# Varying the matmul issue order inside the dense projection loop by weight unit

A Trainium2 kernel in raw Bass, reviewed for correctness before it was run.

## The reference

~~~python
import jax, jax.numpy as jnp
from jax import lax
import numpy as np
D_MODEL = 2048
BATCH = 1
SEQ = 512
DEPTH = 1
PLE_DIM = 256
D_CONV = D_MODEL // 2
CONV_K = 3
D_REC = D_MODEL // 2
HG_HEAD_DIM = 128
HG_HEADS = D_REC // HG_HEAD_DIM
HG_VDIM = D_REC // HG_HEADS
CHUNK = 64
EPS = 1e-6
LB_FLOOR = 1e-30
IN_SPLITS = [D_CONV, D_CONV, D_CONV, D_CONV,
             D_REC, D_REC, D_REC, D_REC,
             D_MODEL, D_MODEL]
IN_COLS = sum(IN_SPLITS)
def rmsnorm(x, g):
    xf = x.astype(jnp.float32)
    y = xf * lax.rsqrt(jnp.mean(xf * xf, axis=-1, keepdims=True) + EPS)
    return (y * g.astype(jnp.float32)).astype(x.dtype)
def causal_dwconv3(u, w):
    up = jnp.pad(u, ((0, 0), (CONV_K - 1, 0), (0, 0)))
    s = u.shape[1]
    return up[:, 0:s] * w[0] + up[:, 1:s + 1] * w[1] + up[:, 2:s + 2] * w[2]
def hgrn2_chunked(q, k, v, log_f):
    bn, sn, h, kd = q.shape
    vd = v.shape[-1]
    n = sn // CHUNK
    def to_chunks(t):
        return t.reshape(bn, n, CHUNK, h, t.shape[-1]).transpose(1, 0, 3, 2, 4)
    qc, kc, vc, fc = to_chunks(q), to_chunks(k), to_chunks(v), to_chunks(log_f)
    causal = jnp.tril(jnp.ones((CHUNK, CHUNK), dtype=bool))[:, :, None]
    causal_f = causal.astype(jnp.float32)
    def step(state, inp):
        qn, kn, vn, fn = inp
        b = jnp.cumsum(fn, axis=2)
        inter = jnp.einsum('bhtk,bhkv->bhtv', qn * jnp.exp(b), state)
        diff = b[:, :, :, None, :] - b[:, :, None, :, :]
        decay = jnp.exp(jnp.where(causal, diff, 0.0)) * causal_f
        a = jnp.einsum('bhtk,bhtsk,bhsk->bhts', qn, decay, kn)
        o = inter + jnp.einsum('bhts,bhsv->bhtv', a, vn)
        b_last = b[:, :, -1:, :]
        state = (jnp.exp(b_last[:, :, 0, :])[..., None] * state
                 + jnp.einsum('bhsk,bhsv->bhkv', kn * jnp.exp(b_last - b), vn))
        return state, o
    s0 = jnp.zeros((bn, h, kd, vd), jnp.float32)
    _, o = lax.scan(step, s0, (qc, kc, vc, fc))
    return o.transpose(1, 0, 3, 2, 4).reshape(bn, sn, h, vd)
def first_inputs(seed: int = 0) -> dict:
    key = jax.random.key(seed)
    ks = jax.random.split(key, 16)
    f32 = jnp.float32
    nrm = lambda k, shp: jax.random.normal(k, shp, f32)
    return {
        "x": nrm(ks[0], (BATCH, SEQ, D_MODEL)),
        "p": nrm(ks[1], (DEPTH, BATCH, SEQ, PLE_DIM)),
        "norm_mix_g": 1.0 + 0.02 * nrm(ks[2], (DEPTH, D_MODEL)),
        "w_in": nrm(ks[3], (DEPTH, D_MODEL, IN_COLS)) * D_MODEL ** -0.5,
        "conv_w": nrm(ks[4], (DEPTH, CONV_K, D_CONV)) * CONV_K ** -0.5,
        "lb_param": 0.1 * nrm(ks[5], (DEPTH, D_REC)),
        "hg_norm_g": 1.0 + 0.02 * nrm(ks[6], (DEPTH, D_REC)),
        "w_a_out": nrm(ks[7], (DEPTH, D_CONV, D_MODEL)) * D_CONV ** -0.5,
        "w_b_out": nrm(ks[8], (DEPTH, D_REC, D_MODEL)) * D_REC ** -0.5,
        "w_o": nrm(ks[9], (DEPTH, D_MODEL, D_MODEL)) * D_MODEL ** -0.5,
        "ple_norm_g": 1.0 + 0.02 * nrm(ks[10], (DEPTH, D_MODEL)),
        "w_ple_gate": nrm(ks[11], (DEPTH, D_MODEL, D_MODEL)) * D_MODEL ** -0.5,
        "w_ple_proj": nrm(ks[12], (DEPTH, PLE_DIM, D_MODEL)) * PLE_DIM ** -0.5,
        "final_norm_g": 1.0 + 0.02 * nrm(ks[13], (D_MODEL,)),
    }
def first_block(x, p, norm_mix_g, w_in, conv_w, lb_param, hg_norm_g, w_a_out, w_b_out,
              w_o, ple_norm_g, w_ple_gate, w_ple_proj, final_norm_g):
    dt = x.dtype
    bn, sn, _ = x.shape
    lb_sm = jax.nn.softmax(lb_param.astype(jnp.float32), axis=0)
    lb_all = jnp.cumsum(lb_sm, axis=0) - lb_sm[0]
    split_idx = [int(s) for s in np.cumsum(IN_SPLITS)[:-1]]
    for i in range(DEPTH):
        h = rmsnorm(x, norm_mix_g[i])
        u = h @ w_in[i]
        c_g, b_g, xa, za, q, fl, iv, og, ga, gb = jnp.split(u, split_idx, axis=-1)
        ya = b_g * causal_dwconv3(c_g * xa, conv_w[i]) * jax.nn.silu(za)
        lb = jnp.clip(lb_all[i], 0.0, 1.0 - 1e-6)
        flf = fl.astype(jnp.float32)
        log_f = jnp.logaddexp(jnp.log(jnp.maximum(lb, LB_FLOOR)),
                              jnp.log1p(-lb) + jax.nn.log_sigmoid(flf))
        kk = (1.0 - lb) * jax.nn.sigmoid(-flf)
        hshape = (bn, sn, HG_HEADS, HG_HEAD_DIM)
        o = hgrn2_chunked(jax.nn.silu(q.astype(jnp.float32)).reshape(hshape),
                          kk.reshape(hshape),
                          iv.astype(jnp.float32).reshape(bn, sn, HG_HEADS, HG_VDIM),
                          log_f.reshape(hshape))
        o = o * lax.rsqrt(jnp.mean(o * o, axis=-1, keepdims=True) + EPS)
        o = o.reshape(bn, sn, D_REC) * hg_norm_g[i].astype(jnp.float32)
        yb = o.astype(dt) * jax.nn.silu(og)
        m = jax.nn.sigmoid(ga) * (ya @ w_a_out[i]) + jax.nn.sigmoid(gb) * (yb @ w_b_out[i])
        x = x + m @ w_o[i]
        gate = jax.nn.sigmoid(rmsnorm(x, ple_norm_g[i]) @ w_ple_gate[i])
        x = x + gate * (p[i] @ w_ple_proj[i])
    return rmsnorm(x, final_norm_g)
ATTN_WIDTH = D_MODEL // 2
HEAD_DIM_ATTN = 128
N_HEADS_ATTN = ATTN_WIDTH // HEAD_DIM_ATTN
DILATION_PATTERNS = ((128, 1), (512, 4), (2048, 16))
RET_WIDTH = D_MODEL // 2
N_HEADS_RET = 4
RET_V_DIM = RET_WIDTH // N_HEADS_RET
RET_QK_DIM = RET_V_DIM // 2
RET_CHUNK = 128
MIX_WIDTH = ATTN_WIDTH + RET_WIDTH
IN_SPLIT_SIZES = (ATTN_WIDTH, ATTN_WIDTH, ATTN_WIDTH, ATTN_WIDTH,
                  N_HEADS_RET * RET_QK_DIM, N_HEADS_RET * RET_QK_DIM, RET_WIDTH, RET_WIDTH)
IN_PROJ_WIDTH = sum(IN_SPLIT_SIZES)
IN_SPLIT_IDX = tuple(int(i) for i in np.cumsum(IN_SPLIT_SIZES)[:-1])
NORM_EPS = 1e-6
MASK_VALUE = -1e30
def rms_norm(x, g):
    xf = x.astype(jnp.float32)
    y = xf * lax.rsqrt(jnp.mean(xf * xf, axis=-1, keepdims=True) + NORM_EPS)
    return (y * g.astype(jnp.float32)).astype(x.dtype)
def alibi_slopes(n_heads):
    return jnp.exp2(-8.0 * (jnp.arange(n_heads, dtype=jnp.float32) + 1.0) / n_heads)
def dilated_window_attention(q, k, v, window, dilation, slopes):
    b, s, h, e = q.shape
    radius = window // (2 * dilation)
    blk = radius
    sub_len = s // dilation
    n_blk = -(-sub_len // blk)
    pad_len = n_blk * blk
    def to_sub(t):
        return t.reshape(b, sub_len, dilation, h, e)
    qs = jnp.pad(to_sub(q), ((0, 0), (0, pad_len - sub_len), (0, 0), (0, 0), (0, 0)))
    qb = qs.reshape(b, n_blk, blk, dilation, h, e)
    def key_windows(t):
        tp = jnp.pad(to_sub(t), ((0, 0), (blk, blk + pad_len - sub_len), (0, 0), (0, 0), (0, 0)))
        tb = tp.reshape(b, n_blk + 2, blk, dilation, h, e)
        return jnp.concatenate([tb[:, :-2], tb[:, 1:-1], tb[:, 2:]], axis=2)
    kw = key_windows(k)
    vw = key_windows(v)
    scores = jnp.einsum('bnirhe,bnjrhe->bnrhij', qb, kw).astype(jnp.float32)
    i_idx = jnp.arange(blk)[:, None]
    j_idx = jnp.arange(3 * blk)[None, :]
    rel = j_idx - blk - i_idx
    key_pos = jnp.arange(n_blk)[:, None] * blk + jnp.arange(3 * blk)[None, :] - blk
    valid = (key_pos >= 0) & (key_pos < sub_len)
    mask = (jnp.abs(rel) <= radius)[None] & valid[:, None, :]
    dist = (jnp.abs(rel) * dilation).astype(jnp.float32)
    bias = -slopes[:, None, None] * dist[None]
    scores = jnp.where(mask[None, :, None, None], scores + bias[None, None, None], MASK_VALUE)
    m = jnp.max(scores, axis=-1, keepdims=True)
    p = jnp.exp(scores - m)
    den = jnp.sum(p, axis=-1)
    o = jnp.einsum('bnrhij,bnjrhe->bnirhe', p, vw.astype(jnp.float32))
    o = o / den.transpose(0, 1, 4, 2, 3)[..., None]
    lse = (m[..., 0] + jnp.log(den)).transpose(0, 1, 4, 2, 3)
    o = o.reshape(b, pad_len, dilation, h, e)[:, :sub_len].reshape(b, s, h, e)
    lse = lse.reshape(b, pad_len, dilation, h)[:, :sub_len].reshape(b, s, h)
    return o, lse
def dilated_attention_mixture(q, k, v):
    slopes = alibi_slopes(q.shape[2])
    outs, lses = [], []
    for window, dilation in DILATION_PATTERNS:
        o, lse = dilated_window_attention(q, k, v, window, dilation, slopes)
        outs.append(o)
        lses.append(lse)
    w = jax.nn.softmax(jnp.stack(lses, axis=0), axis=0)
    o = jnp.sum(w[..., None] * jnp.stack(outs, axis=0), axis=0)
    return o.astype(v.dtype)
def retention_one_direction(q, k, v, log_gamma):
    b, s, h, dk = q.shape
    dv = v.shape[-1]
    c = RET_CHUNK
    n = s // c
    def chunk(t):
        return t.reshape(b, n, c, h, t.shape[-1]).transpose(1, 0, 3, 2, 4)
    qc, kc, vc = chunk(q), chunk(k), chunk(v)
    idx = jnp.arange(c, dtype=jnp.float32)
    rel = idx[:, None] - idx[None, :]
    lg = log_gamma[:, None, None]
    decay = jnp.where(rel[None] >= 0, jnp.exp(jnp.maximum(rel, 0.0)[None] * lg), 0.0).astype(q.dtype)
    xi = jnp.exp((idx[None] + 1.0) * log_gamma[:, None]).astype(q.dtype)[..., None]
    zeta = jnp.exp((c - 1.0 - idx[None]) * log_gamma[:, None]).astype(q.dtype)[..., None]
    g_chunk = jnp.exp(c * log_gamma).astype(q.dtype)[:, None, None]
    def step(state, inp):
        qi, ki, vi = inp
        inner = jnp.einsum('bhid,bhjd->bhij', qi, ki) * decay
        o = jnp.einsum('bhij,bhje->bhie', inner, vi) + jnp.einsum('bhid,bhde->bhie', qi, state) * xi
        state = state * g_chunk + jnp.einsum('bhjd,bhje->bhde', ki * zeta, vi)
        return state, o
    state0 = jnp.zeros((b, h, dk, dv), dtype=q.dtype)
    _, oc = lax.scan(step, state0, (qc, kc, vc))
    return oc.transpose(1, 0, 3, 2, 4).reshape(b, s, h, dv)
def bidirectional_retention(q, k, v, decay_logit_f, decay_logit_b):
    lg_f = jax.nn.log_sigmoid(decay_logit_f.astype(jnp.float32))
    lg_b = jax.nn.log_sigmoid(decay_logit_b.astype(jnp.float32))
    o_f = retention_one_direction(q, k, v, lg_f)
    o_b = jnp.flip(retention_one_direction(jnp.flip(q, 1), jnp.flip(k, 1), jnp.flip(v, 1), lg_b), 1)
    o = (o_f + o_b).astype(jnp.float32)
    o = o * lax.rsqrt(jnp.mean(o * o, axis=-1, keepdims=True) + NORM_EPS)
    return o.astype(v.dtype)
def hybrid_layer(x, c_act, g, w_ada, b_ada, w_in, w_out, dec_f, dec_b):
    b, s, _ = x.shape
    mod = c_act @ w_ada + b_ada
    shift, scale, gate = jnp.split(mod, 3, axis=-1)
    h = rms_norm(x, g) * (1.0 + scale[:, None]) + shift[:, None]
    proj = jnp.einsum('bsd,df->bsf', h, w_in)
    q_a, k_a, v_a, z_a, q_r, k_r, v_r, z_r = jnp.split(proj, IN_SPLIT_IDX, axis=-1)
    q_a = q_a.reshape(b, s, N_HEADS_ATTN, HEAD_DIM_ATTN) * (HEAD_DIM_ATTN ** -0.5)
    k_a = k_a.reshape(b, s, N_HEADS_ATTN, HEAD_DIM_ATTN)
    v_a = v_a.reshape(b, s, N_HEADS_ATTN, HEAD_DIM_ATTN)
    y_a = dilated_attention_mixture(q_a, k_a, v_a).reshape(b, s, ATTN_WIDTH)
    q_r = q_r.reshape(b, s, N_HEADS_RET, RET_QK_DIM)
    k_r = k_r.reshape(b, s, N_HEADS_RET, RET_QK_DIM) * (RET_QK_DIM ** -0.5)
    v_r = v_r.reshape(b, s, N_HEADS_RET, RET_V_DIM)
    y_r = bidirectional_retention(q_r, k_r, v_r, dec_f, dec_b).reshape(b, s, RET_WIDTH)
    y = jnp.concatenate([y_a * jax.nn.silu(z_a), y_r * jax.nn.silu(z_r)], axis=-1)
    out = jnp.einsum('bsf,fd->bsd', y, w_out)
    return x + gate[:, None] * out
def second_inputs(seed: int = 0) -> dict:
    key = jax.random.key(seed)
    ks = jax.random.split(key, 10)
    f32 = jnp.float32
    x = jax.random.normal(ks[0], (BATCH, SEQ, D_MODEL), f32)
    c = jax.random.normal(ks[1], (BATCH, D_MODEL), f32)
    norm_gain = 1.0 + 0.02 * jax.random.normal(ks[2], (DEPTH, D_MODEL), f32)
    w_ada = 0.5 * D_MODEL ** -0.5 * jax.random.normal(ks[3], (DEPTH, D_MODEL, 3 * D_MODEL), f32)
    b_ada = 0.02 * jax.random.normal(ks[4], (DEPTH, 3 * D_MODEL), f32)
    w_in = D_MODEL ** -0.5 * jax.random.normal(ks[5], (DEPTH, D_MODEL, IN_PROJ_WIDTH), f32)
    w_out = MIX_WIDTH ** -0.5 * jax.random.normal(ks[6], (DEPTH, MIX_WIDTH, D_MODEL), f32)
    gamma = 1.0 - jnp.exp2(-5.0 - jnp.arange(N_HEADS_RET, dtype=f32))
    base_logit = jnp.log(gamma) - jnp.log1p(-gamma)
    ret_decay_logit_f = base_logit[None] + 0.1 * jax.random.normal(ks[7], (DEPTH, N_HEADS_RET), f32)
    ret_decay_logit_b = base_logit[None] + 0.1 * jax.random.normal(ks[8], (DEPTH, N_HEADS_RET), f32)
    final_gain = 1.0 + 0.02 * jax.random.normal(ks[9], (D_MODEL,), f32)
    return {"x": x, "c": c, "norm_gain": norm_gain, "w_ada": w_ada, "b_ada": b_ada,
            "w_in": w_in, "w_out": w_out, "ret_decay_logit_f": ret_decay_logit_f,
            "ret_decay_logit_b": ret_decay_logit_b, "final_gain": final_gain}
def second_block(x, c, norm_gain, w_ada, b_ada, w_in, w_out, ret_decay_logit_f, ret_decay_logit_b, final_gain):
    c_act = jax.nn.silu(c)
    h = x
    for layer in range(DEPTH):
        h = hybrid_layer(h, c_act, norm_gain[layer], w_ada[layer], b_ada[layer], w_in[layer],
                         w_out[layer], ret_decay_logit_f[layer], ret_decay_logit_b[layer])
    return rms_norm(h, final_gain)
def setup_inputs(seed=0):
    out = dict(first_inputs(seed))
    for name, value in second_inputs(seed + 1).items():
        if name != "x":
            out[name + "_2"] = value
    return out
def reference(
    x, p, norm_mix_g, w_in, conv_w, lb_param, hg_norm_g, w_a_out, w_b_out, w_o, ple_norm_g,
    w_ple_gate, w_ple_proj, final_norm_g, c_2, norm_gain_2, w_ada_2, b_ada_2, w_in_2, w_out_2,
    ret_decay_logit_f_2, ret_decay_logit_b_2, final_gain_2,
):
    x = first_block(
        x, p, norm_mix_g, w_in, conv_w, lb_param, hg_norm_g, w_a_out, w_b_out, w_o, ple_norm_g,
        w_ple_gate, w_ple_proj, final_norm_g,
    )
    return second_block(
        x, c_2, norm_gain_2, w_ada_2, b_ada_2, w_in_2, w_out_2, ret_decay_logit_f_2,
        ret_decay_logit_b_2, final_gain_2,
    )
_drawn_inputs = setup_inputs
def setup_inputs(seed=0):
    import zlib
    import numpy as np
    out = dict(_drawn_inputs(seed))
    spreads = {}
    factors = {'norm_mix_g': 3.964,
     'hg_norm_g': 8.0,
     'ple_norm_g': 8.0,
     'final_norm_g': 2.703,
     'norm_gain_2': 8.0,
     'b_ada_2': 3.572,
     'final_gain_2': 2.844}
    for name, (base, spread) in spreads.items():
        noise = np.random.default_rng([zlib.crc32(name.encode()), seed]).standard_normal(out[name].shape)
        drawn = base * np.exp(spread * noise) if base else spread * noise
        out[name] = __import__('jax').numpy.asarray(drawn.astype(out[name].dtype))
    for name, factor in factors.items():
        out[name] = (out[name] * factor).astype(out[name].dtype)
    return out
~~~

## The kernel before

This version passed the check below.

Parts that the change does not touch are left out, as marked.

~~~python
from collections import deque
import numpy as np
import concourse.bass as bass
from concourse import mybir
F32 = mybir.dt.float32
F32R = mybir.dt.float32r
F16 = mybir.dt.float16
U16 = mybir.dt.uint16
ALU = mybir.AluOpType
ACT = mybir.ActivationFunctionType
S = 512
D = 2048
EPS = 1e-6
LB_FLOOR = 1e-30
LN_SCALE = 1e15
TOEP = 896
LNEXP = "natural_log_exp_and_others"
SIG = "sigmoid_and_others"
NRAW, NSPL = 4, 3
AHEAD = 2
NDENSE = 6
SCALE = 128.0 ** -0.5
VEC = {}
# ... lines 24 to 28 left out
NVEC = _at
class Signal:
    def __init__(self, nc, name, by=1):
        self.sem, self.by, self.n, self.at = nc.alloc_semaphore(name), by, 0, {}
# ... lines 33 to 49 left out
def write_out(programs):
    asked = {name: None for name in programs}
    moved = True
    while programs and moved:
        moved = False
        for name in list(programs):
            while True:
                q = asked[name]
                if q is not None and q[1] not in q[0].at:
                    break
                moved = True
                try:
                    asked[name] = programs[name].send(None if q is None else q[0].at[q[1]])
                except StopIteration:
                    del programs[name]
                    break
    assert not programs, {name: asked[name][1] for name in programs}
def to_pause(part):
    answer = None
    while True:
        try:
            q = part.send(answer)
        except StopIteration:
            return False
        if q is None:
            return True
        answer = yield q
def to_end(part):
    while (yield from to_pause(part)):
        pass
def idle(n):
    for _ in range(n):
        yield
class Turns:
    def __init__(self):
        self.chores, self.specials, self.pace, self.owed = deque(), deque(), 1.0, 0.0
    def piece(self, queue):
        while queue:
            if (yield from to_pause(queue[0])):
                return
            queue.popleft()
    def after_step(self):
        yield from self.piece(self.chores)
        self.owed += self.pace
        while self.owed >= 1:
            self.owed -= 1
            yield from self.piece(self.specials)
    def rest(self, n):
        if self.specials:
            self.specials.appendleft(idle(n))
    def finish(self, queue):
        while queue:
            yield from self.piece(queue)
class Feed:
    def __init__(self, part):
        self.part, self.n = part, 0
    def upto(self, n):
        while self.n < n:
            self.n += 1
            yield from to_pause(self.part)
GROUPS = []
def _plan():
    cg, bg, xa, za, q, fl, iv, og = [1024 * i for i in range(8)]
    ga, gb = 8192, 10240
    def add(name, w, row0, nk, col0):
        GROUPS.append((name, w, row0, nk, col0))
    for half in range(2):
        for name, c in (("fl", fl), ("q", q), ("iv", iv), ("cg", cg), ("xa", xa), ("bg", bg), ("za", za)):
            add((name, half), "w_in", 0, 16, c + 512 * half)
    for half in range(2):
        add(("og", half), "w_in", 0, 16, og + 512 * half)
    for g in range(4):
        add(("ga", g), "w_in", 0, 16, ga + 512 * g)
        add(("wa", g), "w_a", 0, 8, 512 * g)
    for g in range(4):
        add(("gb", g), "w_in", 0, 16, gb + 512 * g)
        add(("wb", g), "w_b", 0, 8, 512 * g)
    for g in range(4):
        add(("wo", g), "w_o", 0, 16, 512 * g)
    for g in range(4):
        add(("proj", g), "w_proj", 0, 2, 512 * g)
    for g in range(4):
        add(("gate", g), "w_gate", 0, 16, 512 * g)
    qa, ka, va, zat, qr, kr, vr, zr = 0, 1024, 2048, 3072, 4096, 4608, 5120, 6144
    for name, c in ((("qr", 0), qr), (("kr", 0), kr), (("vr", 0), vr), (("vr", 1), vr + 512),
                    (("qa", 0), qa), (("ka", 0), ka), (("va", 0), va),
                    (("qa", 1), qa + 512), (("ka", 1), ka + 512), (("va", 1), va + 512),
                    (("z", 8), zr), (("z", 12), zr + 512), (("z", 0), zat), (("z", 4), zat + 512)):
        add(name, "w_in2", 0, 16, c)
    for g in range(4):
        add(("out", g), "w_out2", 0, 16, 512 * g)
    add(("out", 4), "w_out2", 0, 16, 512 * 3)
_plan()
NK = {name: nk for name, _, _, nk, _ in GROUPS}
FIRST = {}
UNITS = []
for _name, _w, _r, _nk, _c in GROUPS:
    FIRST[_name] = len(UNITS)
    for _k in range(0, _nk, 2):
        _row = _r + (_k + 8) % 16 * 128 if _name[0] == "out" else _r + _k * 128
        UNITS.append((_w, _row, _c))
HALF = [slice(0, 256), slice(256, 512)]
KORDER = list(range(8, 16)) + list(range(8))
PLAIN = {"iv", "vr", "va"}
STEP = {name: (1, 4, 2)[n % 3] for n, (name, _, _, _, _) in enumerate(GROUPS) if name[0] not in PLAIN}
STEP["out", 4] = STEP["out", 3]
def channels(row, name, i):
    step = STEP.get(name, 1)
    return row.rearrange("p (b n t) -> p b t n", n=128, t=step)[:, i // step, i % step]
def lay_channels(weights):
    weights = {w: a.copy() for w, a in weights.items()}
    for name, w, _, _, col in GROUPS:
        step = STEP.get(name, 1)
        if step > 1 and name != ("out", 4):
            a = weights[w]
            rows = a[:, col:col + 512].reshape(-1, 4 // step, step, 128)
            a[:, col:col + 512] = rows.transpose(0, 1, 3, 2).reshape(-1, 512)
    return weights
def hi_upto(n, k):
    if n < 2:
        return k + 1
    return min(n + AHEAD if n or k else 0, len(UNITS) - 1) + 1
def lo_upto(n, k):
    return hi_upto(n, k) if n < 2 else min(hi_upto(n, k), n + AHEAD + k % 2)
def load_upto(n, k):
    return min(lo_upto(n, k) + NRAW, len(UNITS))
def feed_upto(k, nk, ahead):
    return min((k if k < 2 else k - k % 2 + 1) + 1 + ahead, nk)
def build(nc, xT, pT, vec, logits, cst, masks, ident, w_in, w_a, w_b, w_o, w_gate, w_proj,
          w_ada, crow, w_in2, w_out2, out):
    weights = {"w_in": w_in, "w_a": w_a, "w_b": w_b, "w_o": w_o, "w_gate": w_gate, "w_proj": w_proj,
               "w_in2": w_in2, "w_out2": w_out2}
    T, A, V, G, Y = (Engine(e) for e in (nc.tensor, nc.scalar, nc.vector, nc.gpsimd, nc.sync))
    base = 16512
    def sb(name, shape, dt, at):
        return nc.alloc_sbuf_tensor_at(name, [128] + shape, dt, offset=base + at)
    RAW = sb("RAW", [NRAW, 2, 512], F32, 0)
    WH = sb("WH", [NSPL, 2, 512], F32R, 16384)
    WL = sb("WL", [NSPL, 2, 512], F32R, 28672)
    XH = sb("XH", [16, 512], F32R, 40960)
    XL = sb("XL", [16, 512], F32R, 73728)
    C0 = 106496
    ONES_R = sb("ONES_R", [128], F32R, C0)
    ONES = ONES_R[:, :].bitcast(F32)
    ONE0 = sb("ONE0", [128], F32, 73728 + 10 * 2048)
    IDN = sb("IDN", [128], F32, C0 + 512)
    MASK = sb("MASK", [8, 128], U16, C0 + 1024)
    VV = sb("V", [NVEC], F32, C0 + 3072)
    MOD = sb("MOD", [48], F32, C0 + 3072 + 4 * NVEC)
    SM = sb("SM", [96], F32, C0 + 3264 + 4 * NVEC)
    LOGI = sb("LOGI", [8], F32, C0 + 3648 + 4 * NVEC)
    W0 = C0 + 3680 + 4 * NVEC
    def vcol(name, j):
        a, w = VEC[name]
        assert j < w
        return VV[:, a + j:a + j + 1]
    def vall(name):
        a, w = VEC[name]
        return VV[:, a:a + w]
    bank = [nc.alloc_psum_tensor(f"bank{i}", [128, 512], F32) for i in range(8)]
    dense = Signal(nc, "dense_matmuls")
    side = Signal(nc, "side_matmuls")
    hi = Signal(nc, "weights_hi")
    lo = Signal(nc, "weights_lo")
    xhi = Signal(nc, "operand_hi")
    xlo = Signal(nc, "operand_lo")
    ev_a = Signal(nc, "bank_read_by_act")
    ev_d = Signal(nc, "bank_read_by_dve")
    act = Signal(nc, "act_work")
    dve = Signal(nc, "dve_work")
    pool = Signal(nc, "pool_work")
    raw = [Signal(nc, f"raw{i}", 16) for i in range(NRAW)]
    ld = {name: Signal(nc, f"load_{name}", 16) for name in
          ("vec", "log", "idn", "msk", "x0", "x1", "x2", "x4", "x7", "x11", "w0", "xt0", "xt1", "xt2", "xt3", "p", "cst",
           "ada0", "ada1", "ada2", "c", "x3_0", "x3_1", "x3_2", "x3_3")}
    stored = Signal(nc, "out_stored", 16)
    spilled = Signal(nc, "x3_spilled", 16)
    age = list(range(8))
    held = {b: None for b in range(8)}
    banks = {}
    shared = [False]
    def take(n, low, high):
        got = [b for b in age if shared[0] or low <= b < high][:n]
        for b in got:
            age.remove(b)
            age.append(b)
        return got
    def special_bank(key, by, event):
        b = take(1, NDENSE, 8)[0]
        banks[key] = b
        was, held[b] = held[b], (by, event)
        return bank[b], was
    def free_by(name):
        return ev_a if name[0] in ("iv", "cg", "ga", "gb", "proj", "gate", "kr", "vr", "qa", "ka", "va") else ev_d
    pe_turns, act_turns, dve_turns, sp_turns = Turns(), Turns(), Turns(), Turns()
    def pe_dense(name, xh, xl, ready, swap=False, kmap=None, fed=False, cols=slice(0, 512)):
        nk = NK[name]
        mine = take(4, 0, NDENSE)
        banks[name] = mine
        gone = [held[b] for b in mine]
        for i, b in enumerate(mine):
            held[b] = (free_by(name), (name, i))
        for k in range(nk):
            n = FIRST[name] + k // 2
            s = n % NSPL
            if fed and k == 0:
                work = [(0, i, (j,)) for j in range(3) for i in range(4)]
            elif fed and k == 1:
                work = [(1, i, (0, 1, 2)) for i in range(4)]
            else:
                work = [(k - k % 2 + j, i + k % 2 * 2, (0, 1, 2)) for i in range(2) for j in range(2)]
            for q, i, parts in work:
                kk = kmap[q] if kmap else q
                b = mine[i]
                c = slice(i * 128, i * 128 + 128)
                if swap:
                    pairs = [(xh[:, kk, c], WH[:, s, q % 2]), (xl[:, kk, c], WH[:, s, q % 2]),
                             (xh[:, kk, c], WL[:, s, q % 2])]
                else:
                    high, low = (channels(t[:, s, q % 2], name, i) for t in (WH, WL))
                    pairs = [(high, xh[:, kk]), (high, xl[:, kk]), (low, xh[:, kk])]
                for j in parts:
                    l, r = pairs[j]
                    if j == 0:
                        T.wait_ge(hi, (yield hi, n if n or q else "first"))
                        T.wait_ge(xhi, (yield xhi, (ready, kk)))
                        if q == 0 and gone[i]:
                            T.wait_ge(gone[i][0], (yield gone[i]))
                    if j == 1:
                        T.wait_ge(xlo, (yield xlo, (ready, kk)))
                    if j == 2:
                        T.wait_ge(lo, (yield lo, n if n or q else "first"))
                    first, final = q == 0 and j == 0, q == nk - 1 and j == 2
                    ins = nc.tensor.matmul(bank[b][:, cols], l, r[:, cols], start=first, stop=final)
                    done = [(name, i)] * (j == 2 and q == nk - 1)
                    done += [("unit", n)] * (j == 2 and k % 2 == 1 and (q, i) == work[-1][:2])
                    if done:
                        ins.then_inc(dense.sem, dense.step(*done))
            if name[0] == "z" and k == 15:
                pe_turns.rest(2)
            yield from pe_turns.after_step()
    made = {"hi": 0, "lo": 0, "load": 0}
    def act_dense(name, feed=None, ahead=2):
        for k in range(NK[name]):
            n = FIRST[name] + k // 2
            while made["hi"] < hi_upto(n, k):
                m = made["hi"]
                made["hi"] += 1
                if m == 0:
                    yield from feed.upto(1)
                    A.wait_ge(ld["w0"], (yield ld["w0"], 0))
                    nc.scalar.copy(WH[:, 0, 0], RAW[:, 0, 0]).then_inc(hi.sem, hi.step("first"))
                    A.wait_ge(raw[0], (yield raw[0], 0))
                    nc.scalar.copy(WH[:, 0, 1], RAW[:, 0, 1]).then_inc(hi.sem, hi.step(0))
                    continue
                A.wait_ge(raw[m % NRAW], (yield raw[m % NRAW], m))
                if m >= NSPL:
                    A.wait_ge(dense, (yield dense, ("unit", m - NSPL)))
                nc.scalar.copy(WH[:, m % NSPL], RAW[:, m % NRAW]).then_inc(hi.sem, hi.step(m))
            if feed:
                yield from feed.upto(feed_upto(k, NK[name], ahead))
            if name[0] == "z" and k == 15:
                act_turns.rest(2)
            yield from act_turns.after_step()
    def dve_dense(name, feed=None, ahead=2):
        for k in range(NK[name]):
            n = FIRST[name] + k // 2
            while made["lo"] < lo_upto(n, k):
                m = made["lo"]
                made["lo"] += 1
                if m == 0:
                    yield from feed.upto(1)
                    for k2, event in ((0, "first"), (1, 0)):
                        V.wait_ge(hi, (yield hi, event))
                        nc.vector.tensor_tensor(WL[:, 0, k2], RAW[:, 0, k2], WH[:, 0, k2].bitcast(F32), ALU.subtract
                                                ).then_inc(lo.sem, lo.step(event))
                    continue
                V.wait_ge(hi, (yield hi, m))
                if m >= NSPL:
                    V.wait_ge(dense, (yield dense, ("unit", m - NSPL)))
                nc.vector.tensor_tensor(WL[:, m % NSPL], RAW[:, m % NRAW], WH[:, m % NSPL].bitcast(F32),
                                        ALU.subtract).then_inc(lo.sem, lo.step(m))
                if 0 <= m - FIRST["qr", 0] < 8:
                    yield from shift_dve(m)
            if feed:
                yield from feed.upto(feed_upto(k, NK[name], ahead))
            if name[0] == "z" and k == 15:
                dve_turns.rest(2)
            yield from dve_turns.after_step()
    def shift_dve(m):
        for k2 in range(2):
            k = 2 * (m - FIRST["qr", 0]) + k2
            row, col = RAW[:, m % NRAW, k2], MOD[:, k:k + 1]
            if k == 0:
                V.wait_ge(dve, (yield dve, "mod"))
                nc.vector.tensor_scalar(BQ[:, :], row, col, None, ALU.mult).then_inc(dve.sem, dve.step(("bq", 0)))
            else:
                V.wait_ge(dve, (yield dve, ("bq", k - 1)))
                nc.vector.scalar_tensor_tensor(out=BQ[:, :], in0=row, scalar=col, in1=BQ[:, :], op0=ALU.mult,
                                               op1=ALU.add).then_inc(dve.sem, dve.step(("bq", k)))
    def load_unit():
        m = made["load"]
        made["load"] += 1
        w, row, col = UNITS[m]
        if m >= NRAW:
            Y.wait_ge(lo, (yield lo, m - NRAW))
            if 0 <= m - NRAW - FIRST["qr", 0] < 8:
                Y.wait_ge(dve, (yield dve, ("bq", 2 * (m - NRAW - FIRST["qr", 0]) + 1)))
        nc.sync.dma_start(RAW[:, m % NRAW], weights[w][row:row + 256, col:col + 512]
                          .rearrange("(k p) n -> p k n", p=128)
                          ).then_inc(raw[m % NRAW].sem, raw[m % NRAW].step(m))
    def sp_dense(name):
        for k in range(NK[name]):
            n = FIRST[name] + k // 2
            while made["load"] < load_upto(n, k):
                yield from load_unit()
            yield from sp_turns.after_step()
    def ones_sum(out, src, event=None, start=True, stop=True):
        ins = nc.tensor.matmul(out[:, :], ONES, src, start=start, stop=stop)
        if event:
            ins.then_inc(side.sem, side.step(event))
    def ones_sum2(out, high, low, event):
        nc.tensor.matmul(out[:, :], ONES_R[:, :], high, start=True, stop=False)
        nc.tensor.matmul(out[:, :], ONES_R[:, :], low, start=False, stop=True
                         ).then_inc(side.sem, side.step(event))
    def rsqrt_act(key, m, y):
        A.use(LNEXP)
        A.wait_ge(dve, (yield dve, (key, "m")))
        nc.scalar.activation(y, m, ACT.Ln).then_inc(act.sem, act.step((key, "ln")))
        A.wait_ge(act, (yield act, (key, "ln")))
        nc.scalar.activation(y, y, ACT.Exp, scale=-0.5).then_inc(act.sem, act.step((key, "y")))
    def rsqrt_dve(key, scale, m, y, t):
        yield from mean_dve(key, scale, m)
        yield from root_dve(key, m, y, t)
    def mean_dve(key, scale, m, eps=EPS):
        V.wait_ge(side, (yield side, (key, "sum")))
        nc.vector.tensor_scalar(m, bank[banks[key]][:, :], scale, eps, ALU.mult, ALU.add
                                ).then_inc(dve.sem, dve.step((key, "m")))
    def root_dve(key, m, y, t):
        V.wait_ge(act, (yield act, (key, "y")))
        nc.vector.tensor_tensor(t, y, y, ALU.mult).then_inc(dve.sem, dve.step((key, "t0")))
        V.wait_ge(dve, (yield dve, (key, "t0")))
        nc.vector.scalar_tensor_tensor(out=t, in0=t, scalar=-0.5, in1=m, op0=ALU.mult, op1=ALU.mult
                                       ).then_inc(dve.sem, dve.step((key, "t")))
        V.wait_ge(dve, (yield dve, (key, "t")))
        nc.vector.scalar_tensor_tensor(out=y, in0=t, scalar=1.5, in1=y, op0=ALU.add, op1=ALU.mult
                                       ).then_inc(dve.sem, dve.step((key, "r")))
    X0 = sb("X0", [16, 512], F32, W0)
    XH1 = sb("XH1", [16, 512], F32R, W0 + 32768)
    XL1 = sb("XL1", [16, 512], F32R, W0 + 65536)
    R0 = sb("R0", [512], F32, W0 + 98336)
    SC = sb("SC", [5, 512], F32, 73728 + 11 * 2048)
    xv = xT.rearrange("(k p) s -> p k s", p=128)
    SQ_AT = (0, 1, 3, 4)
    XLOADS = ([0], [1], [2, 3], [4, 5, 6], [7, 8, 9, 10], [11, 12, 13, 14, 15])
    xload = {k: ld[f"x{ks[0]}"] for ks in XLOADS for k in ks}
    LBV, T8, A8, L1P, OML = (SM[:, 8 * i:8 * i + 8] for i in range(5))
    NA8 = SM[:, 40:48]
    LF = sb("LF", [4, 512], F32, W0)
    KK = sb("KK", [4, 512], F32, W0 + 8192)
    Q = sb("Q", [4, 512], F32, W0 + 16384)
    VN = sb("VN", [4, 512], F32, W0 + 24576)
    O = sb("O", [8, 512], F32, W0 + 32768)
    YA = sb("YA", [8, 512], F32, W0 + 49152)
    CGB = sb("CGB", [4, 514], F32, W0 + 65536)
    RR = sb("RR", [512], F32, W0 + 73760)
    EE = sb("EE", [2, 512], F32, W0 + 75808)
    XX = sb("XX", [3, 512], F32, W0 + 79904)
    EL = sb("EL", [512], F32R, W0 + 75808)
    EH = sb("EH", [512], F32R, W0 + 79904 + 4096)
    AT = sb("AT", [2560], F32, W0 + 86048)
    TMP = sb("TMP", [2, 512], F32, W0 + 94240)
    ATD = AT[:, :].rearrange("p (c x) -> p c x", x=640)[:, :, 0:128]
    CH = [slice(128 * c, 128 * c + 128) for c in range(4)]
    def feed_raw_act():
        A.wait_ge(ld["vec"], (yield ld["vec"], 0))
        for k in range(16):
            A.wait_ge(xload[k], (yield xload[k], 0))
            nc.scalar.activation(XH1[:, k], X0[:, k], ACT.Copy, scale=vcol("mix_g", k)
                                 ).then_inc(xhi.sem, xhi.step(("raw", k)))
            for j in range(max(k - 2, 0) if k < 11 else k - 1, 16 if k == 15 else k if k > 9 else k - 1):
                if j > 4:
                    A.wait_ge(dve, (yield dve, ("acc0", j - 4)))
                nc.scalar.activation(SC[:, SQ_AT[j % 4] if j else 2], X0[:, j], ACT.Square
                                     ).then_inc(act.sem, act.step(("sq0", j)))
            if k == 8:
                nc.scalar.dma_start(MASK[:, :, :], masks.rearrange("p (l t) -> p l t", l=8)
                                    ).then_inc(ld["msk"].sem, ld["msk"].step(0))
            if k == 9:
                nc.scalar.dma_start(IDN[:, :], ident).then_inc(ld["idn"].sem, ld["idn"].step(0))
            if k == 10:
                nc.scalar.dma_start(LOGI[:, :], logits.partition_broadcast(128)
                                    ).then_inc(ld["log"].sem, ld["log"].step(0))
            yield
    def feed_raw_dve():
        V.wait_ge(ld["vec"], (yield ld["vec"], 0))
        for k in range(16):
            V.wait_ge(xhi, (yield xhi, ("raw", k)))
            nc.vector.scalar_tensor_tensor(
                out=XL1[:, k], in0=X0[:, k], scalar=vcol("mix_g", k), in1=XH1[:, k].bitcast(F32),
                op0=ALU.mult, op1=ALU.subtract).then_inc(xlo.sem, xlo.step(("raw", k)))
            for j in range(k - 2, 16 if k == 15 else k - 1):
                if j > 0:
                    V.wait_ge(act, (yield act, ("sq0", j)))
                    if j > 1:
                        V.wait_ge(dve, (yield dve, ("acc0", j - 1)))
                    nc.vector.tensor_tensor(SC[:, 2], SC[:, 2], SC[:, SQ_AT[j % 4]], ALU.add
                                            ).then_inc(dve.sem, dve.step(("acc0", j)))
            yield
    def feed_h_act():
        for k in range(16):
            A.wait_ge(dve, (yield dve, ("nrm", k)))
# ... lines 462 to 531 left out
    FT = [CGB[:, i, 2:514] for i in range(4)]
    FU = [EE[:, 0], EE[:, 1], XX[:, 0], XX[:, 1]]
# ... lines 534 to 725 left out
    def hgrn_act(i, hh):
# ... lines 727 to 743 left out
        for lev in range(1, 10):
            h = 1 << (lev - 1)
            E = EE[:, lev % 2]
# ... lines 747 to 753 left out
            if lev > 2:
                A.wait_ge(dve, (yield dve, ("xl", hh, lev - 2)))
            elif hh % 4 == 0:
                A.wait_ge(dve, (yield dve, ("lf", half, 3)))
            elif lev == 1:
                A.wait_ge(dve, (yield dve, (("hn", hh - 1), "r")))
            else:
# ... lines 761 to 786 left out
    def hgrn_dve(i, hh):
# ... lines 788 to 807 left out
        for lev in range(1, 10):
            h, u = 1 << (lev - 1), lev % 2
            E, X = EE[:, u], level_rows(lev)
# ... lines 811 to 815 left out
            if lev > 4:
                V.wait_ge(side, (yield side, ("prod", hh, lev - 4)))
            elif hh % 4:
                V.wait_ge(dve, (yield dve, ("o", hh - 1)))
            nc.vector.tensor_tensor(vw(X)[:, :, h:], vw(q)[:, :, h:], vw(E)[:, :, h:], ALU.mult
# ... lines 821 to 855 left out
    YH = sb("YH", [8, 512], F32R, W0)
    YL = sb("YL", [8, 512], F32R, W0 + 16384)
    M = sb("M", [16, 512], F32, W0 + 49152)
    SG = sb("SG", [4, 512], F32, W0 + 81920)
    AST = sb("AST", [3, 512], F32, W0 + 90112)
    CB = sb("CB", [2, 512], F32, W0 + 96256)
    PART = sb("PART", [192], F32, W0 + 100352)
    SGT = sb("SGT", [512], F32, C0 + 1024)
# ... lines 864 to 880 left out
    def silu_act(name, tmp):
        for i in range(4):
            A.wait_ge(dense, (yield dense, (name, i)))
            if i > 1:
                A.wait_ge(dve, (yield dve, ("silu", name, i - 2)))
            elif name in tmp:
                A.wait_ge(dve, (yield dve, ("silu", tmp[name], i + 2)))
            A.use(SIG)
# ... lines 889 to 899 left out
    SILU_BEFORE = {("za", 1): ("za", 0), ("og", 0): ("za", 1), ("og", 1): ("og", 0)}
# ... lines 901 to 913 left out
    YA_MADE = [(dve, ("silu", ("za", j // 4), j % 4)) for j in range(8)]
    O_MADE = [(dve, ("silu", ("og", j // 4), j % 4)) for j in range(8)]
    M_MADE = [(dve, ("m", j)) for j in range(16)]
# ... lines 917 to 922 left out
    def ada_sp():
# ... lines 924 to 929 left out
        for n in range(192):
            q, t = divmod(n, 48)
            if n + 3 < 192:
                Y.wait_ge(dve, (yield dve, ("ada", n)))
                load_ada(n + 3)
            if t == 8 and q < 3:
                load_c(q + 1)
            yield
# ... lines 938 to 945 left out
    def ada_act():
        yield from c_act(0)
        yield
        for n in range(192):
            q, t = divmod(n, 48)
            if t == 24 and q < 3:
                yield from c_act(q + 1)
            yield
# ... lines 954 to 956 left out
    def ada_dve():
        yield from c_dve(0)
        yield
        for n in range(192):
            q, t = divmod(n, 48)
            if t == 32 and q < 3:
                yield from c_dve(q + 1)
            V.wait_ge(ld[f"ada{n % 3}"], (yield ld[f"ada{n % 3}"], n))
# ... lines 965 to 976 left out
    XT = sb("XT", [16, 512], F32, W0 + 49152)
    X1 = sb("X1", [16, 512], F32, W0)
    PH = sb("PH", [2, 512], F32R, W0 + 32768)
    PL = sb("PL", [2, 512], F32R, W0 + 36864)
    PR = sb("PR", [2, 512], F32, W0 + 40960)
    AC = sb("AC", [2, 512], F32, W0 + 45056)
    GT = sb("GT", [4, 512], F32, W0 + 81920)
    NN = sb("NN", [4, 512], F32, W0 + 90112)
    SQ2 = sb("SQ2", [6, 512], F32, W0 + 32768)
    BQ = sb("BQ", [512], F32, W0 + 98688)
    BV = SM[:, 8:12]
    R1, R12 = NN[:, 1], NN[:, 3]
    GG = SM[:, 64:80]
    GF = SM[:, 48:64]
    x3_dram = nc.dram_tensor("x3_dram", [128, 16, 512], F32, kind="Internal").ap()
# ... lines 992 to 1087 left out
    YY = sb("Y", [16, 512], F32, W0 + 32768)
    V2 = sb("V2", [4, 1024], F32, W0)
    KB = sb("KB", [4, 512], F32, W0)
    VB = sb("VB", [4, 512], F32, W0 + 8192)
    KA0 = sb("KA0", [4, 512], F32, W0 + 16384)
    VA0 = sb("VA0", [4, 512], F32, W0 + 24576)
    PT = sb("PT", [4, 512], F32, W0 + 65536)
    PL2 = sb("PL2", [4, 512], F32R, W0 + 65536)
    YR = sb("YR", [16, 512], F32R, W0 + 32768)
    VR = sb("VR", [4, 1024], F32R, W0)
    KR = [sb("KR0", [4, 512], F32R, W0 + 16384), sb("KR1", [4, 512], F32R, W0)]
    VAR = [sb("VR0", [4, 512], F32R, W0 + 24576), sb("VR1", [4, 512], F32R, W0 + 8192)]
    TR = sb("TR", [4, 512], F32R, W0 + 81408)
    PR0 = sb("PR0", [4, 512], F32R, W0 + 16384)
    PP = sb("PP", [2, 512], F32, W0 + 73728)
    TB = sb("TB", [TOEP], F32, W0 + 77824)
    TN = sb("TN", [4, 512], F32, W0 + 81408)
    CT = sb("CT", [2, TOEP], F16, W0 + 89600)
    CM = sb("CM", [3, TOEP], F16, W0 + 93184)
    LG = SM[:, 80:88]
    L8 = SM[:, 88:96]
    TQ = sb("TQ", [2, 512], F32R, W0 + 81408)
    SS = sb("SS", [8], F32, W0 + 98560)
    TP = TN[:, 0:2].rearrange("p a b -> p (a b)")[:, 0:TOEP]
    QH = sb("QH", [512], F32R, W0 + 98624)
    KH = sb("KH", [512], F32R, C0 + 1024)
# ... lines 1114 to 1124 left out
    HEADS = [("r", r) for r in range(4)] + [("h", h) for h in range(8)]
    NEXT = dict(zip(HEADS, HEADS[1:]))
    EARLIER = dict(zip(HEADS[1:], HEADS))
# ... lines 1128 to 1326 left out
    def attention_act(h, left):
# ... lines 1328 to 1336 left out
        for i in range(4):
# ... lines 1338 to 1352 left out
            if i == 2:
# ... lines 1354 to 1357 left out
                nc.scalar.copy(KR[h // 4][:, h % 4].rearrange("p (c t) -> p c t", c=4),
                               Vt[:, :, 128 * (h % 4):128 * (h % 4) + 128]
                               ).then_inc(act.sem, act.step(("avh", h)))
            if i == 3 and h < 7:
                yield from high_act(NEXT["h", h])
            yield
# ... lines 1364 to 1368 left out
    def attention_dve(h, left):
        sl = -float(2.0 ** -(h + 1))
        def soft(i):
# ... lines 1372 to 1374 left out
            if i > 1:
                V.wait_ge(side, (yield side, ("at", h, i - 2)))
            elif h:
                V.wait_ge(side, (yield side, ("at", h - 1, i + 2)))
            nc.vector.tensor_tensor_reduce(P, bank[banks["as", h, i]][:, :], TB[:, 384 - 128 * i:896 - 128 * i],
# ... lines 1380 to 1432 left out
    TZ = sb("TZ", [4, 512], F32, W0 + 81408)
# ... lines 1434 to 1438 left out
    ZNEXT = {8: 12, 12: 0, 0: 4}
    ZBASE = (8, 12, 0, 4)
# ... lines 1441 to 1462 left out
    def pe():
# ... lines 1464 to 1522 left out
        for half in range(2):
            K, Vt = (KB, VB) if half else (KA0, VA0)
            yield from pe_dense(("qa", half), XH, XL, "h2")
            while half and left:
                yield from turns.piece(turns.specials)
            yield from pe_dense(("ka", half), XH, XL, "h2")
# ... lines 1529 to 1531 left out
        for zb in ZBASE:
            yield from pe_dense(("z", zb), XH, XL, "h2")
            while zb < 8 and any(zb <= h < zb + 4 for h in heads):
                yield from turns.piece(turns.specials)
            if zb == 4:
# ... lines 1537 to 1581 left out
    def act_program():
# ... lines 1583 to 1588 left out
        for half in range(2):
            if half:
                yield from act_dense(("fl", 1))
                yield from turns.finish(turns.specials)
            work = forget_act(half)
            yield from to_pause(work)
            turns.chores.append(work)
            yield from act_dense(("q", half), None if half else h_feed["act"])
            yield from turns.finish(turns.chores)
# ... lines 1598 to 1752 left out
        for half in range(2):
            K, Vt = (KB, VB) if half else (KA0, VA0)
            yield from act_dense(("qa", half))
            for i in range(4):
                A.wait_ge(dense, (yield dense, (("qa", half), i)))
                nc.scalar.activation(YY[:, 4 * half + i], bank[banks["qa", half][i]][:, :], ACT.Copy, scale=SCALE
                                     ).then_inc(ev_a.sem, ev_a.step((("qa", half), i)))
            while half and left:
                yield from turns.piece(turns.specials)
            for name, dst in (("ka", K), ("va", Vt)):
# ... lines 1763 to 1770 left out
        for zb in ZBASE:
# ... lines 1772 to 1774 left out
            yield from act_dense(("z", zb))
            while zb < 8 and any(zb <= h < zb + 4 for h in heads):
                yield from turns.piece(turns.specials)
            if zb == 4:
# ... lines 1779 to 1931 left out
    def dve_program():
# ... lines 1933 to 1940 left out
        for half in range(2):
            if half:
                yield from dve_dense(("fl", 1))
                yield from turns.finish(turns.specials)
            work = forget_dve(half)
            yield from to_pause(work)
            turns.chores.append(work)
            yield from dve_dense(("q", half), None if half else h_feed["dve"])
            yield from turns.finish(turns.chores)
# ... lines 1950 to 2076 left out
        for half in range(2):
            yield from dve_dense(("qa", half))
            while half and left:
                yield from turns.piece(turns.specials)
            yield from dve_dense(("ka", half))
# ... lines 2082 to 2084 left out
        for zb in ZBASE:
# ... lines 2086 to 2088 left out
            yield from dve_dense(("z", zb))
            while zb < 8 and any(zb <= h < zb + 4 for h in heads):
                yield from turns.piece(turns.specials)
            if zb == 4:
# ... lines 2093 to 2241 left out
def kernel(**inputs):
# ... lines 2243 to 2264 left out
    args = {k[3:]: nc.dram_tensor(k, v.shape, mybir.dt.from_np(v.dtype), kind="ExternalInput").ap()
            for k, v in arrays.items()}
    out = nc.dram_tensor("out", (D, S), F32, kind="ExternalOutput").ap()
# ... lines 2268 to 2271 left out
~~~

## The change

The change varies the order in which `pe_dense` issues the matmuls of a weight unit, after the first two K steps of a group. Depending on `n % 4`, each K step of a unit keeps its old order, issues all high×high products before the correction products, issues the `xl` product before the `xh` product, or walks K-major across the two banks. Every unit still adds the same three products per (K tile, bank) into the same PSUM banks. The completion marks stay on the last matmul of the unit and of each bank.

~~~diff
--- before.py
+++ after.py
@@ -257,8 +257,14 @@
             elif fed and k == 1:
                 work = [(1, i, (0, 1, 2)) for i in range(4)]
             else:
                 work = [(k - k % 2 + j, i + k % 2 * 2, (0, 1, 2)) for i in range(2) for j in range(2)]
+                if k > 1 and n % 4 == 1:
+                    work = [(q, i, (j,)) for j in range(3) for q, i, _ in work]
+                elif k > 1 and n % 4 == 2:
+                    work = [(q, i, (1, 0, 2)) for q, i, _ in work]
+                elif k > 1 and n % 4 == 3:
+                    work = sorted(work)
             for q, i, parts in work:
                 kk = kmap[q] if kmap else q
                 b = mine[i]
                 c = slice(i * 128, i * 128 + 128)
~~~

## The check

The check is the build for the chip, then a run in the instruction-level simulator with its race detector on. The run must end, and the outputs must be finite and agree with the reference within bounds. The ways it can end:

A. it passes
B. a data race: two accesses to the same memory (SBUF, PSUM or DRAM) that nothing orders, a PSUM bank conflict among them
C. a semaphore race: a wait that different increments can meet, or an increment or clear that is not ordered with a wait and can change what the wait sees
D. deadlock or hang: instructions wait on each other for ever, whether the build finds the cycle, the simulator stops, or the run times out
E. NaN or inf turns up in an output or on the way
F. wrong values: finite, but they differ from the reference by more than the check allows
G. a read of memory that was never written or still holds another tile's data, or an access out of bounds
H. the build refuses the kernel: no space, an operand or instruction that the hardware rules do not allow, or a check of the builder such as low-precision accumulation
I. the chip stops the program with an error

## The review, before the run

Only the PE's issue order changes. The questions are whether start, stop and completion marks still sit on the right matmul, and whether each operand's wait still precedes its first read.

**Marks and PSUM**
- `first` needs `q == 0`. All three new orders require `k > 1`, so q ≥ 2 and the start flag is untouched.
- `n % 4 == 1`: the list is j-major over four (q, i) pairs and ends with j=2 of the last pair. `("unit", n)` fires once, after all reads of WH and WL. For each bank the j=2 product of q=nk-1 is still the last write, so `stop` and `(name, i)` are right.
- `n % 4 == 3`: `sorted(work)` gives (k-1,2),(k-1,3),(k,2),(k,3) on odd k. The last item is still (k,3), and q=nk-1 is last for each bank. Safe.
- `n % 4 == 2`: parts `(1, 0, 2)` still end in j=2. Safe for marks.
- Semaphore counts are unchanged: one unit increment per unit and one per (name, i), with the last of each group shared by both. `proj` has nk=2 and never reaches the new code.
- fp32 accumulation order changes only at rounding level.

**Deadlock**
Each step waits for the same set of events as before, and none of them depends on a matmul later in that step. No new cycle appears.

**Slot reuse**
ACT overwrites `WH[:, m % NSPL]` only after `("unit", m - NSPL)`, which still follows every read. The write-after-read side is safe.

**Operand waits: the doubtful place**
The waits are tied to j:
- j=0 waits `hi` and `xhi`.
- j=1 waits only `xlo`.
- j=2 waits `lo`.

But `pairs[1]` is `(high, xl[:, kk])`, or `(xl, WH)` under `swap`. The j=1 product therefore also reads WH. It had no `hi` wait of its own because j=0 always came earlier. With `(1, 0, 2)`, the first matmul of a unit reads `WH[:, s, 0]` before `T.wait_ge(hi, (yield hi, n ...))`. The j-major order of `n % 4 == 1` keeps j=0 first and is not affected.

Could something else order that read after ACT's `nc.scalar.copy(WH[:, m % NSPL], ...)`?
- **Fed groups, by accident yes.** In `("fl", 0)`, n=2 starts at k=4. ACT writes hi 2 at step k=2 (`hi_upto(1, 2)` = 3). It feeds raw 4 only afterwards. The `xlo` wait for raw 4 therefore carries hi 2. n=6 is likely covered too.
- **Unfed groups, no.** `("iv", 0)` is units 16–23. Unit 18 (k=4) uses slot 0.
  - ACT issues hi 18 at unit 16 (`hi_upto(16, 0)` = 19), gated by raw 18 and unit 15.
  - Before its first unit-18 matmul the PE has waited on hi 17 and lo 17, and lo 17 carries only hi 17.
  - The `xlo` values for h were met during `("q", 0)`.
  - The `gone` waits occur only at q=0, and they concern banks of fl, emptied before hi 18 is issued.

So nothing visible orders ACT's write of WH slot 0 before the PE's read. The same shape recurs in this and later unfed groups at n=22, 26 and so on, wherever no side matmul happens to wait on later ACT work.

The Trainium skill's architecture overview says engines run in parallel and only semaphores build a dependency. ACT normally runs ahead: a unit is 24 matmuls of 512 columns, so hi n is probably finished in time and the numbers would likely be right. That is timing rather than ordering, and a happens-before detector flags it. If the copy is late, the PE multiplies by unit n-3's weights.

Least trusted: the `(1, 0, 2)` branch against the `if j == 0` wait on `hi`.

A 7%, B 86%, C 1%, D 1%, E 0.5%, F 2.5%, G 1%, H 0.5%, I 0.5%.

Forecast: B.

## The result

The version failed with a data race.

~~~text
RaceCondition: Single-core race (core 0)
READ(WH_50) without proper synchronization with prior op WRITE(WH_50) which is Activation instruction #59, but this READ is only synchronized with Activation instructions through #57.
Prior Instruction I-743 : ACT TensorCopy wait:S[dense_matmuls]>=11 out=[dt.float32r@WH_50_set+1024:[[3072, 128], [1, 1024]]] in=[dt.float32@RAW_49_set+2048:[[4096, 128], [1, 1024]]]  update:S[weights_hi]++1
Current Instruction I-776 :  PE Matmult wait:S[operand_lo]>=21 out=[dt.float32@bank4_set:[[512, 128], [1, 512]]] in=[dt.float32r@XL_53_set+2048:[[8192, 128], [1, 512]], dt.float32r@WH_50_set+1024:[[3072, 128], [4, 128]]] start_tensor_calc=False stop_tensor_calc=False tile_size=(128, 128) tile_position=(0, 0) 
~~~

## The repair

A later version passed the same check. Against the failing version:

~~~diff
--- before.py
+++ after.py
@@ -270,19 +270,19 @@
                 c = slice(i * 128, i * 128 + 128)
                 if swap:
                     pairs = [(xh[:, kk, c], WH[:, s, q % 2]), (xl[:, kk, c], WH[:, s, q % 2]),
                              (xh[:, kk, c], WL[:, s, q % 2])]
                 else:
                     high, low = (channels(t[:, s, q % 2], name, i) for t in (WH, WL))
                     pairs = [(high, xh[:, kk]), (high, xl[:, kk]), (low, xh[:, kk])]
                 for j in parts:
                     l, r = pairs[j]
-                    if j == 0:
+                    if j == parts[0]:
                         T.wait_ge(hi, (yield hi, n if n or q else "first"))
                         T.wait_ge(xhi, (yield xhi, (ready, kk)))
                         if q == 0 and gone[i]:
                             T.wait_ge(gone[i][0], (yield gone[i]))
                     if j == 1:
                         T.wait_ge(xlo, (yield xlo, (ready, kk)))
                     if j == 2:
                         T.wait_ge(lo, (yield lo, n if n or q else "first"))
                     first, final = q == 0 and j == 0, q == nk - 1 and j == 2
~~~

## Why

**The fault.** In `pe_dense` the only wait on the high weights sits under `if j == 0:`:

`T.wait_ge(hi, (yield hi, n if n or q else "first"))`

The product j=1 also reads the high weights, as `pairs[1]` is `(high, xl[:, kk])`. While j=0 always came first for each pair (q, i), that one wait covered both products. The new branch for `n % 4 == 2` issues the parts as `(1, 0, 2)`. The first matmul of such a unit then reads `WH` after waiting on `xlo` only. The `hi` wait follows one matmul later.

**Counting the message out.**
- `WH` has three slots of 2 × 512 elements, so `WH_50_set+1024` is the start of slot 1; the write covers the whole slot and the read its first half. The write takes its input from `RAW_49_set+2048`, which is slot 2 of four. Together they give m % 3 = 1 and m % 4 = 2, so m = 10, 22, 34 and so on.
- The write waits for `dense_matmuls>=11`. Units 0 to 6 give 7 increments. The group ("fl", 0) adds one each for i = 0, 1 and 2, and one more that marks i = 3 and unit 7 together. That makes 11, so the wait is `("unit", 7)` = m − 3, and m = 10.
- The read waits for `operand_lo>=21`. The 16 raw operands plus 5 give h tile 4. `XL_53_set+2048` is row 4 of `XL`, so kk = 4.
- Unit 10 is at k = 4 of ("q", 0), and 10 % 4 = 2. The weight step `[4, 128]` is that group's `STEP` of 4. The output is `bank4`: ("fl", 0) took banks 0 to 3, so ("q", 0) starts at bank 4 with i = 0.

The failing read is therefore the first matmul of step k = 4 in ("q", 0), with j = 1. The write is ACT's copy of unit 10 into `WH[:, 1]`, its instruction #59. Everything the PE had waited on by then reaches ACT only through #57.

**The repair.** `if j == parts[0]:` attaches the `hi`, `xhi` and `gone` waits to whichever product comes first. In the `(1, 0, 2)` order they now precede the j=1 matmul. The increment of `hi` rides on the copy itself, so this is a true ordering of write before read and not a silenced check. Where `parts` is `(j,)`, in the fed k = 0 step and in the `n % 4 == 1` branch, the waits are reached again on j=1 and j=2. Those events were already met at j=0, so the repeats change no order.

The `xlo` wait stays on j=1 and the `lo` wait on j=2, each before the only product that reads that operand. The reordered lists themselves stay as they were.

**Not settled.** In the printed part of `act_dense`, unit 10's copy comes at step 0 of ("q", 0), ahead of that step's `feed.upto`. If ACT produced the h tiles only after that, and the `xlo` step for tile 4 waited on them, that step would have carried the copy. The tool shows that it did not. Most of the body of `feed_h_act`, the DVE's feed for h and the opening of `act_program` are left out, so the exact route by which ACT is known only through #57 cannot be read. Nor does the run say which later units would have been reported.

## On a chip

Yes, it could: the Trainium skill's architecture overview says engines run in parallel and synchronize only through semaphores, so a late ACT copy would let the PE multiply by what slot 1 held before, the weights of unit 7. By the code ACT works up to two units ahead, so the copy may often land in time. No chip run is shown.

## The review in hindsight

The letter and the cause were right. The deciding step was to list what each product reads against what each `j` waits for, and to see that j=1 reads `WH` with no `hi` wait of its own.

One step was loose. Under "Fed groups, by accident yes" only n = 2 and n = 6 of ("fl", 0) were counted, and the first exposed read was then sought at unit 18 in ("iv", 0). But ("q", 0) is fed as well, by `yield from act_dense(("q", half), None if half else h_feed["act"])`, and its units 8 to 15 contain n = 10 and n = 14, both with `n % 4 == 2`. Unit 10 is where the tool stopped. The review treated ("q", 0) only as the place where the `xlo` values were met. Whether that group was covered depended on how the h tiles are fed, and most of that code, `feed_h_act` among it, is left out, so it should have been held open.

## What to carry to other kernels

When the order of operations inside a loop changes, list for each operation every buffer it reads, and check that the wait for each buffer comes before the first reader in the new order. A wait keyed to one branch may have been serving later operations that read the same buffer. Place it no later than the first issued operation that reads the buffer, as the repair does. Do not count on another semaphore carrying the order by accident: that may hold in one group and fail in the next.
